# A change to a kernel

A Trainium2 kernel in raw Bass. Each change is traced through the code before it is run; then its result is given, and at the end why.

## The inputs

From the reference program:

~~~python
D_MODEL = 1024
BATCH = 1
SEQ = 512
DEPTH = 2
N_MIXERS = 4
F32 = jnp.float32
ROPE_THETA = 10000.0
DEEPNORM_ALPHA = (2.0 * DEPTH) ** 0.25
DEEPNORM_BETA = (8.0 * DEPTH) ** -0.25
LN_EPS = 1e-5
NEG_INF = -1e30
D_FF = ((8 * D_MODEL + 3 * 256 - 1) // (3 * 256)) * 256
RWKV_HEAD_DIM = 64
RWKV_HEADS = D_MODEL // RWKV_HEAD_DIM
RWKV_LORA_DECAY = 64
RWKV_LORA_ICLR = 64
RWKV_LORA_GATE = 128
RWKV_GN_EPS = 64e-5
GDN_HEAD_DIM = 128
GDN_HEADS = D_MODEL // GDN_HEAD_DIM
GDN_CONV = 4
GDN_CHUNK = 64
GDN_QKV = 3 * GDN_HEADS * GDN_HEAD_DIM
GDN_PROJ = 4 * GDN_HEADS * GDN_HEAD_DIM + 2 * GDN_HEADS
DIFF_HEADS = 8
DIFF_HEAD_DIM = D_MODEL // (2 * DIFF_HEADS)
ATTN_Q_BLOCK = 128
SWA_HEAD_DIM = 64
SWA_Q_HEADS = D_MODEL // SWA_HEAD_DIM
SWA_KV_HEADS = SWA_Q_HEADS // 8
SWA_WINDOW = 128
SWA_QKV = (SWA_Q_HEADS + 2 * SWA_KV_HEADS) * SWA_HEAD_DIM
N_MIXERS_2 = 2
SSD_D_INNER = 2 * D_MODEL
SSD_HEAD_DIM = 64
SSD_N_HEADS = SSD_D_INNER // SSD_HEAD_DIM
SSD_N_GROUPS = 4
def setup_inputs(seed=0):
    out = dict(first_inputs(seed))
    for name, value in second_inputs(seed + 1).items():
        if name != "x":
            out[name + "_2"] = value
    return out
def setup_inputs(seed=0):
    import zlib
    import numpy as np
    out = dict(_drawn_inputs(seed))
    spreads = {}
    factors = {'rwkv_w1': 5.496,
     'rwkv_w2': 5.271,
     'rwkv_a0': 3.896,
     'rwkv_gn_g': 6.497,
     'rwkv_gn_b': 7.539,
     'gdn_norm_g': 6.526,
     'ssd_conv_b_2': 3.652,
     'ssd_d_2': 8.0,
     'ssd_norm_w_2': 4.989,
     'moe_b_router_group_2': 8.0,
     'moe_b_router_expert_2': 8.0}
    for name, (base, spread) in spreads.items():
        noise = np.random.default_rng([zlib.crc32(name.encode()), seed]).standard_normal(out[name].shape)
        drawn = base * np.exp(spread * noise) if base else spread * noise
        out[name] = jnp.asarray(drawn.astype(out[name].dtype))
    for name, factor in factors.items():
        out[name] = (out[name] * factor).astype(out[name].dtype)
    return out
~~~

## The kernel

This version passes the check below. Parts that the changes do not touch are left out, as marked.

~~~python
import concourse.bass as bass
import numpy as np
from concourse import mybir
from concourse.alu_op_type import AluOpType as ALU
from contextlib import ExitStack
F32 = mybir.dt.float32
I32 = mybir.dt.int32
U32 = mybir.dt.uint32
ACT = mybir.ActivationFunctionType
AX = mybir.AxisListType
P = 128
T = 512
D = 1024
TT = T // P
DK = D // P
BANK = 512
LAYERS = 2
ALPHA = (2.0 * LAYERS) ** 0.25
LN_EPS = 1e-5
D_FF = ((8 * D + 3 * 256 - 1) // (3 * 256)) * 256
FK = D_FF // P
CH = 128
NC = T // CH
A_MU, A_W0, A_A0, A_KK, A_KA, A_RK, A_C = 0, 48, 56, 64, 72, 80, 88
# ... lines 25 to 29 left out
class Stage:
    def __init__(self, nc, name):
        self.nc, self.name, self.stack, self.sems = nc, name, ExitStack(), []
    def sb(self, name, shape, dt=F32):
        return self.stack.enter_context(self.nc.sbuf_tensor(f"{self.name}_{name}", shape, dt))
    def ps(self, name, shape, dt=F32):
        return self.stack.enter_context(self.nc.psum_tensor(f"{self.name}_{name}", shape, dt))
    def sem(self, name):
        s = self.stack.enter_context(self.nc.semaphore(f"{self.name}_{name}"))
        self.sems.append(s)
        return s
    def __enter__(self):
        return self
    def __exit__(self, kind, value, trace):
        if kind is None:
            ids = sorted(s.num for s in self.sems)
            at = 0
            while at < len(ids):
# ... lines 48 to 50 left out
                self.nc.gpsimd.sem_clear(range(ids[at], ids[to] + 1))
                at = to + 1
# ... lines 53 to 55 left out
class Chain:
    def __init__(self, eng, sem, start=0):
        self.eng, self.sem, self.n = eng, sem, start
    def __call__(self, ins):
        self.n = self.n + 1
        ins.then_inc(self.sem, 1)
        self.eng.wait_ge(self.sem, self.n)
def accumulate(nc, out, pairs):
    for i, (lhsT, rhs) in enumerate(pairs):
        last = nc.tensor.matmul(out, lhsT, rhs, start=(i == 0), stop=(i == len(pairs) - 1))
# ... lines 66 to 98 stand in the diff
                step(nc.gpsimd.memset(k.ident[:, :], 0.0))
                step(nc.gpsimd.affine_select(out=k.ident[:, :], in_=k.ident[:, :], compare_op=ALU.not_equal,
                                             fill=1.0, base=0, pattern=[[-1, P]], channel_multiplier=1))
                step(nc.gpsimd.memset(k.causal[:, :, :], 1.0))
                for i, base in enumerate((-1, 0)):
# ... lines 104 to 109 left out
                for lv in range(7):
# ... lines 111 to 113 left out
                    for base, pattern, cm in ((0, [[-2 * b, g], [0, 2 * b]], 1),
                                              (b - 1, [[2 * b, g], [0, 2 * b]], -1),
                                              (-b, [[0, g], [1, 2 * b]], 0)):
                        step(nc.gpsimd.affine_select(out=m, in_=m, compare_op=ALU.is_ge, fill=0.0, base=base,
# ... lines 118 to 220 stand in the diff
        turned, taken_a, taken_d = st.sem("turned"), st.sem("taken_by_act"), st.sem("taken_by_dve")
        with nc.Block() as block:
# ... lines 223 to 233 left out
            def take(eng, half, taken):
                for g in range(half, TT * 2, 2):
                    tt = g // 2
                    eng.wait_ge(turned, g + 1)
                    if scale is None:
                        dst = k.ut[:, half * 4:half * 4 + 4, 1 + tt * P:1 + (tt + 1) * P]
                        src = ps[:, g % 4, :].rearrange("p (m t) -> p m t", m=4)
# ... lines 241 to 254 left out
            def _(act):
                take(act, 0, taken_a)
            @block.vector
            def _(dve):
                take(dve, 1, taken_d)
class Norm:
    def __init__(self, nc, k, st, ga, g, b, turn, out):
        self.nc, self.k, self.ga, self.g, self.b, self.turn, self.out = nc, k, ga, g, b, turn, out
# ... lines 263 to 266 left out
        self.first_done, self.second_done, self.turned, self.taken = (st.sem("first_half_done"), st.sem("second_half_done"),
                                                                      st.sem("turned"), st.sem("taken"))
        self.stored, self.pool_step = st.sem("stored"), st.sem("pool_step")
# ... lines 270 to 303 left out
        step = Chain(pool, self.pool_step)
# ... lines 305 to 336 left out
def project_norm_stage(nc, k, name, h, n_k, w, ga_row, ln_g, ln_b, turn, out):
    RING, PER = 4, 2
    loads = n_k // PER
    HEAD = max(0, loads - RING)
    with Stage(nc, name) as st:
        ring = st.sb("ring", [P, RING, PER, D])
# ... lines 343 to 346 left out
        loaded = [st.sem(f"loaded{i}") for i in range(RING)]
        rows_in, used, made, dstep = st.sem("rows_in"), st.sem("used"), st.sem("made"), st.sem("dve_step")
        wv = w.rearrange("(k p) n -> p k n", p=P)
        with nc.Block() as block:
            @block.sync
            def _(sp):
                for n in range(loads):
                    if n >= RING:
                        sp.wait_ge(used, n - RING + 1)
                    sp.dma_start(ring[:, n % RING, :, :], wv[:, n * PER:(n + 1) * PER, :]).then_inc(loaded[n % RING], 16)
                norm.store(sp)
# ... lines 358 to 382 left out
            def _(act):
                act.dma_start(g[:, :], row_broadcast(ln_g)).then_inc(rows_in, 16)
                act.dma_start(b[:, :], row_broadcast(ln_b)).then_inc(rows_in, 16)
                if ga is not None:
                    act.dma_start(ga[:, :], row_broadcast(ga_row)).then_inc(rows_in, 16)
# ... lines 388 to 393 left out
            def _(dve):
                step = Chain(dve, dstep)
                dve.wait_ge(rows_in, 48 if ga is not None else 32)
                for tt in range(TT):
                    dve.wait_ge(made, tt + 1)
                    norm.vector_tile(step, tt, [y[:, tt, half, :] for half in range(2)])
            @block.gpsimd
# ... lines 401 to 407 stand in the diff
        h = outer.sb("h", [P, FK, T])
        with Stage(nc, f"ffn_in{l}") as st:
# ... lines 410 to 474 stand in the diff
RWKV_DECAY = -float(np.exp(-0.5))
def inverse_stage(nc, k, name, lt, n_items):
    LEVELS = 7
    W = 4 * P
    with Stage(nc, name) as st:
        ltm = st.sb("ltm", [P, 2, 2, W])
        src = st.sb("src", [P, 2, W])
# ... lines 482 to 489 left out
        with nc.Block() as block:
# ... lines 491 to 530 left out
            def _(act):
                with act.Fori(0, N) as i:
# ... lines 533 to 535 left out
                    for lv in range(1, LEVELS):
                        for s in range(2):
                            n = i * (2 * LEVELS) + (2 * lv + s)
                            act.wait_ge(x_made, n + 1)
                            act.activation(lx[:, s, :], px[:, s, :], ACT.Copy).then_inc(x_taken, 1)
            @block.vector
            def _(dve):
                identity = k.ident[:, :].rearrange("p (a t) -> p a t", a=1).to_broadcast([P, 4, P])
                with dve.Fori(0, N) as i:
# ... lines 545 to 558 left out
                    for s in range(2):
                        dve.wait_ge(zt_made, i * (2 * LEVELS - 2) + (2 * (LEVELS - 2) + s + 1))
# ... lines 561 to 567 stand in the diff
        kh = outer.sb("kh", [P, DK, T])
        v = outer.sb("v", [P, TT, D])
        carry = outer.sb("carry", [P, DK, NC])
        bonus = outer.sb("bonus", [P, TT, RWKV_HEADS])
        with Stage(nc, "rwkv_proj") as st:
            CW, RING = 256, 2
            ring = st.sb("ring", [P, RING, DK, CW])
# ... lines 575 to 579 left out
            ps = st.ps("ps", [P, 8, BANK])
            loaded = [st.sem(f"loaded{i}") for i in range(RING)]
            lora_in, mixed, made, taken, dstep = (st.sem("lora_in"), st.sem("mixed"), st.sem("made"), st.sem("taken"),
                                                  st.sem("dve_step"))
            with nc.Block() as block:
                @block.sync
                def _(sp):
                    n = 0
                    for i in range(3):
                        wv = p["w_rkv"][i].rearrange("(k p) n -> p k n", p=P)
# ... lines 590 to 673 left out
                st.sem("dve_step"), st.sem("sq_done"), st.sem("norm_done"), st.sem("cum_done"), st.sem("exp_done"),
# ... lines 675 to 760 left out
        with Stage(nc, "rwkv_rec") as rec:
            ITEMS, GR = NC * 4, 4
# ... lines 763 to 766 left out
            with Stage(nc, "rwkv_low") as st:
                ps = st.ps("ps", [P, 2, 2, BANK])
                zeroed, made, taken = st.sem("zeroed"), st.sem("made"), st.sem("taken")
                with nc.Block() as block:
                    @block.gpsimd
                    def _(pool):
                        nc.gpsimd.memset(lt[:, :, :], 0.0).then_inc(zeroed, 1)
                    @block.tensor
                    def _(pe):
                        for n in range(ITEMS):
# ... lines 777 to 784 left out
                            last.then_inc(made, 1)
                    @block.vector
                    def _(dve):
                        dve.wait_ge(zeroed, 1)
                        for n in range(ITEMS):
                            dve.wait_ge(made, n + 1)
# ... lines 791 to 794 left out
                            last.then_inc(taken, 1)
            inverse_stage(nc, k, "rwkv_inv", lt, ITEMS)
            with Stage(nc, "rwkv_scan") as st:
# ... lines 798 to 802 left out
                ps = st.ps("ps", [P, 8, BANK])
                names = ("zeroed", "ka_made", "ka_taken", "rb_made", "rb_taken", "tok_made", "tok_taken", "rhs_made", "rhs_taken",
# ... lines 805 to 811 stand in the diff
                        nc.gpsimd.memset(ka[:, :, :, :, :, :], 0.0).then_inc(s["zeroed"], 1)
                        nc.gpsimd.memset(state[:, :, :], 0.0).then_inc(s["zeroed"], 1)
                    @block.tensor
                    def _(pe):
                        pe.wait_ge(s["zeroed"], 3)
                        def parts(n):
# ... lines 818 to 826 left out
                        def b_by_queries_and_turned(n):
                            if n >= 1:
                                pe.wait_ge(s["rhs_taken"], n)
                            for side, pair, j, f in parts(n):
                                last = nc.tensor.matmul(ps[:, 2 + side, pair * P:(pair + 1) * P], bh[f, j, chunk(n // GR)],
                                                        ar[f, j, 1, chunk(n // GR)], start=True, stop=True)
                            last.then_inc(s["rb_made"], 1)
                            if n >= 1:
                                pe.wait_ge(s["tok_taken"], n)
                            for pair in range(2):
                                for w, src in enumerate((bh, kh)):
                                    last = nc.tensor.transpose(ps[:, 7, (2 * w + pair) * P:(2 * w + pair + 1) * P],
                                                               src[:, 2 * (n % GR) + pair, chunk(n // GR)], k.ident[:, :])
# ... lines 840 to 842 left out
                        for n in range(ITEMS):
# ... lines 844 to 870 left out
                            for side, pair, j, f in hs:
# ... lines 872 to 874 left out
                                nc.tensor.matmul(out, rb[:, b, q * P:(q + 1) * P], u[:, b, q, :], start=False, stop=False)
                                last = nc.tensor.matmul(out, ar[f, j, 1, chunk(c)], state[f, j, :], start=False, stop=True)
                            last.then_inc(s["y_made"], 1)
                            pe.wait_ge(s["tok_taken"], n + 1)
                            for side, pair, j, f in hs:
                                h, q = 2 * j + side, side * 2 + pair
                                out = ps[f, 6, 256 + pair * HD:256 + (pair + 1) * HD]
# ... lines 882 to 887 stand in the diff
                            act.wait_ge(s["tok_made"], n + 1)
                            act.activation(tok[:, n % 2, :, :], ps[:, 7, :].rearrange("p (a t) -> p a t", a=4), ACT.Copy).then_inc(s["tok_taken"], 1)
                        take_turned(0)
                        for n in range(ITEMS):
                            c, g, b = n // GR, n % GR, n % 2
                            act.wait_ge(s["u_made"], n + 1)
                            act.activation(u[:, b, :, :], ps[:, 6, 0:256].rearrange("p (a t) -> p a t", a=4), ACT.Copy).then_inc(s["u_taken"], 1)
# ... lines 895 to 897 left out
                            for side in range(2):
# ... lines 899 to 904 stand in the diff
                        dve.wait_ge(s["zeroed"], 3)
# ... lines 906 to 912 left out
                        def take_b(n):
                            dve.wait_ge(s["rb_made"], n + 1)
                            for side in range(2):
# ... lines 916 to 921 stand in the diff
                            c, g, b = n // GR, n % GR, n % 2
# ... lines 923 to 933 left out
                            if scale is not None:
# ... lines 935 to 940 stand in the diff
                diff, mix = st.sb("diff", [P, 2, T]), ar[:, :, 0, :]
                sg = st.sb("sg", [P, T])
                gng, gnb = st.sb("gng", [P, D]), st.sb("gnb", [P, D])
# ... lines 944 to 946 left out
                gate = st.ps("gate", [P, 2, BANK])
# ... lines 948 to 955 left out
                rows = lambda ap: ap.rearrange("p (a n) -> p a n", a=1).to_broadcast([P, TT, D])
# ... lines 957 to 1032 left out
def conv_projection_stage(nc, k, name, w_in, col0, n_tiles, dst, taps, tok_w, tok_dst, small_w, small_dst, bias=None):
    CW, RING = 256, 3
    chunks = [w_in[:, col0 + c * CW:col0 + (c + 1) * CW] for c in range(n_tiles * P // CW)]
# ... lines 1036 to 1041 left out
        ring = st.sb("ring", [P, RING, DK, CW])
# ... lines 1043 to 1045 left out
        ps = st.ps("ps", [P, 7, BANK])
        pss = st.ps("pss", [P, TT, NS])
        loaded = [st.sem(f"loaded{i}") for i in range(RING)]
        small_in, made, raw_done, conv_done, silu_done, tok_taken, zeroed, dstep, small_made, small_taken = (
            st.sem(n) for n in ("small_in", "made", "raw_done", "conv_done", "silu_done", "tok_taken", "zeroed", "dve_step",
                                "small_made", "small_taken"))
# ... lines 1052 to 1126 left out
    def __init__(self, st, name, shape):
        self.e = st.sb(f"{name}_e", shape)
        self.abs_done, self.ln_done, self.mid = st.sem("abs_done"), st.sem("ln_done"), st.sem("exp_mid")
    def vector(self, nc, dve, step, x):
        nc.vector.scalar_tensor_tensor(self.e[:, :, :], x, -1.0, x, ALU.mult, ALU.max).then_inc(self.abs_done, 1)
        dve.wait_ge(self.ln_done, 1)
        step(nc.vector.tensor_scalar(x, x, 0.0, None, ALU.max))
        step(nc.vector.tensor_tensor(x, x, self.e[:, :, :], ALU.add))
    def scalar(self, act):
        act.wait_ge(self.abs_done, 1)
        act.activation(self.e[:, :, :], self.e[:, :, :], ACT.Exp, scale=-1.0).then_inc(self.mid, 1)
        act.wait_ge(self.mid, 1)
        act.activation(self.e[:, :, :], self.e[:, :, :], ACT.Ln, bias=1.0).then_inc(self.ln_done, 1)
def transpose_stage(nc, k, name, jobs):
    with Stage(nc, name) as st:
        ps = st.ps("ps", [P, 4, BANK])
        made, taken_a, taken_d = st.sem("made"), st.sem("taken_by_act"), st.sem("taken_by_dve")
# ... lines 1144 to 1153 left out
            def _(act):
                for n in range(0, len(jobs), 2):
                    act.wait_ge(made, n + 1)
                    act.activation(jobs[n][1], ps[:, n % 4, :].rearrange("p (a t) -> p a t", a=4), ACT.Copy).then_inc(taken_a, 1)
            @block.vector
            def _(dve):
                for n in range(1, len(jobs), 2):
                    dve.wait_ge(made, n + 1)
                    nc.vector.tensor_copy(jobs[n][1], ps[:, n % 4, :].rearrange("p (a t) -> p a t", a=4)).then_inc(taken_d, 1)
def gdn_stages(nc, k, a, ga_row, ln_g, ln_b, turn, out):
    H, HW = GDN_HEADS, P
    w_in = a["gdn_w_in"][0]
    with Stage(nc, "gdn") as outer:
# ... lines 1167 to 1189 left out
                    def _(sp):
                        sp.dma_start(dt_row[:, :], row_broadcast(a["gdn_dt_bias"][0])).then_inc(s["rows_in"], 16)
                        sp.dma_start(alog_row[:, :], row_broadcast(a["gdn_a_log"][0])).then_inc(s["rows_in"], 16)
                        sp.wait_ge(s["rows_in"], 32)
# ... lines 1194 to 1247 left out
        with Stage(nc, "gdn_rec") as rec:
            ITEMS = NC * 2
# ... lines 1250 to 1254 left out
                ps = st.ps("ps", [P, 2, 4, BANK])
# ... lines 1256 to 1272 left out
                    def _(act):
                        for n in range(ITEMS):
                            act.wait_ge(s["arg_done"], n + 1)
                            act.activation(dec[:, n % 2, :, :], dec[:, n % 2, :, :], ACT.Exp).then_inc(s["exp_done"], 1)
# ... lines 1277 to 1305 left out
                            nc.vector.tensor_tensor(lt[:, n, :], lt[:, n, :], ps[:, b, 3, :], ALU.mult).then_inc(s["taken"], 1)
# ... lines 1307 to 1311 left out
                ps = st.ps("ps", [P, 6, 4, P])
# ... lines 1313 to 1317 left out
                    def _(pool):
                        nc.gpsimd.memset(state[:, :, :], 0.0).then_inc(s["zeroed"], 1)
# ... lines 1320 to 1404 left out
        rows_in, var_done, root_done, dstep = st.sem("rows_in"), st.sem("var_done"), st.sem("root_done"), st.sem("dve_step")
# ... lines 1406 to 1411 left out
            def _(sp):
                sp.dma_start(gr[:, :], row_broadcast(g_row)).then_inc(rows_in, 16)
                sp.wait_ge(rows_in, 16)
            @block.scalar
            def _(act):
                act.wait_ge(var_done, 1)
                act.activation(ss[:, :], ss[:, :], ACT.Sqrt).then_inc(root_done, 1)
# ... lines 1419 to 1437 left out
    w_in = a["ssd_w_in_2"][0]
# ... lines 1439 to 1457 left out
                sums = st.ps("sums", [P, 2, TT, H])
# ... lines 1459 to 1462 left out
                    def _(sp):
                        sp.dma_start(dt_row[:, :], row_broadcast(a["ssd_dt_bias_2"][0])).then_inc(s["rows_in"], 16)
                        sp.dma_start(alog_row[:, :], row_broadcast(a["ssd_a_log_2"][0])).then_inc(s["rows_in"], 16)
                        sp.dma_start(d_row[:, :], row_broadcast(a["ssd_d_2"][0])).then_inc(s["rows_in"], 16)
                        sp.wait_ge(s["rows_in"], 48)
# ... lines 1468 to 1502 left out
                ps = st.ps("ps", [P, 6, BANK])
# ... lines 1504 to 1558 left out
                    def _(act):
                        for n in range(NC * G):
                            act.wait_ge(s["arg_done"], n + 1)
                            act.activation(dec[:, n % 2, :, :], dec[:, n % 2, :, :], ACT.Exp).then_inc(s["exp_done"], 1)
# ... lines 1563 to 1610 left out
def attention_stages(nc, k, a, ln_g, ln_b, turn, out):
# ... lines 1612 to 1614 left out
    with Stage(nc, "att") as outer:
# ... lines 1616 to 1624 left out
                loaded, dstep, ready, done = st.sem("loaded"), st.sem("dve_step"), st.sem("ready"), st.sem("done")
# ... lines 1626 to 1633 left out
                    def _(sp):
                        sp.dma_start(pos_i[:, :], a["positions_2"][0].rearrange("(j r) -> j r", r=R)).then_inc(loaded, 16)
                        sp.wait_ge(loaded, 16)
# ... lines 1637 to 1657 left out
                    def _(act):
                        act.wait_ge(ready, 1)
                        act.activation(sin[:, :, :], sin[:, :, :], ACT.Sin).then_inc(done, 1)
                        act.activation(cos[:, :, :], cos[:, :, :], ACT.Sin).then_inc(done, 1)
            with Stage(nc, "att_proj") as st:
                RING, CB = 2, 3 * G
                ring = st.sb("ring", [P, RING, DK, HB])
                t1, t2 = st.sb("t1", [P, 2, H, ROPE_HALF]), st.sb("t2", [P, 2, H, ROPE_HALF])
                ps = st.ps("ps", [P, 8, BANK])
                loaded = [st.sem(f"loaded{i}") for i in range(RING)]
                made, taken, dstep = st.sem("made"), st.sem("taken"), st.sem("dve_step")
                with nc.Block() as block:
                    @block.sync
                    def _(sp):
                        for n in range(CB):
                            if n >= RING:
                                sp.wait_ge(made, R * (n - RING + 1))
                            sp.dma_start(ring[:, n % RING, :, :], w_qkv[:, n * HB:(n + 1) * HB].rearrange("(k p) n -> p k n", p=P)).then_inc(loaded[n % RING], 16)
# ... lines 1676 to 1711 left out
        with Stage(nc, "att_core") as st:
# ... lines 1713 to 1725 left out
            ITEMS = R * H
# ... lines 1727 to 1905 left out
                def _(act):
                    act.wait_ge(s["exp_asked"], 1)
                    act.activation(eg[:, :, :], eg[:, :, :], ACT.Exp).then_inc(s["exp_done"], 1)
                    act.wait_ge(s["exp_asked"], 2)
                    act.activation(ew[:, :], ew[:, :], ACT.Exp).then_inc(s["exp_done"], 1)
# ... lines 1911 to 2009 left out
                              st.ps("py", [P, 2, HALF]))
            x_in, gu_in, d_in, stored = ([st.sem(f"{n}{b}") for b in range(2)] for n in ("x_in", "gu_in", "d_in", "stored"))
# ... lines 2012 to 2100 left out
                def _(pool):
                    more = pairs_after_first(pool)
                    for b in range(2):
                        pool.wait_ge(stored[b], 32 * more + 32)
# ... lines 2105 to 2113 left out
                        nc.vector.tensor_tensor(h[:, b, :], hs[:, b, :], pg[:, b, 1, 0:HH], ALU.mult).then_inc(s["h_done"], 1)
# ... lines 2115 to 2131 left out
                def _(sp):
                    sp.dma_start(g[:, :], row_broadcast(a["ln_g_2"][l, 1])).then_inc(rows_in, 16)
                    sp.dma_start(b[:, :], row_broadcast(a["ln_b_2"][l, 1])).then_inc(rows_in, 16)
                    norm.store(sp)
# ... lines 2136 to 2144 left out
                def _(pe):
                    for tt in range(TT if turn is not None else 0):
                        if tt >= 2:
                            pe.wait_ge(norm.taken, (tt - 1) * 2)
                        norm.tensor_tile(pe, tt, ps[:, tt % 2, :, :])
                @block.scalar
                def _(act):
                    for tt in range(TT):
                        norm.scalar_tile(act, tt)
                        norm.take(act, tt, ps[:, tt % 2, :, :])
# ... lines 2155 to 2163 left out
def program(nc, a, out):
    ga_dram = nc.dram_tensor("ga_rows", (LAYERS, 2, D), F32).ap()
    r8 = lambda v: v.rearrange("(t p) -> t p", p=P)
    with ExitStack() as stack:
        sb = lambda name, shape, dt=F32: stack.enter_context(nc.sbuf_tensor(name, shape, dt))
        k = Kept()
        k.x = sb("x_tok", [P, TT, D])
        k.ut = sb("ut", [P, DK, T + 1])
        k.ident, k.ones, k.per_head = sb("ident", [P, P]), sb("ones", [P, P]), sb("per_head", [P, P])
# ... lines 2173 to 2194 stand in the diff
        moe_stages(nc, k, a, 1, *after(7))
class Kept:
# ... lines 2197 to 2213 left out
~~~

## The check

Each version is built for the chip and then run in the instruction-level simulator with its race detector on. The run must end, and the outputs must be finite and agree with the reference within bounds. A version can fail by a data race, a semaphore race, a deadlock, NaN or inf, wrong values, a read of memory that it has not written, or a refusal by the build. The simulator fills memory that was never written with NaN and refuses most reads of bytes that still belong to an earlier tile.

## Change 1, to the kernel above

~~~diff
--- before.py
+++ after.py
@@ -66,33 +66,142 @@
     return last
 def row_broadcast(ap):
     return ap.rearrange("(a n) -> a n", a=1).to_broadcast([P, ap.shape[0]])
-def constants_stage(nc, k, tables, x):
+class Ada:
+    CW = 512
+    CHUNKS = 6 * D // CW
+    ROW = (4, 5, 10, 11)
+    def __init__(self, nc, k, st, ada_w, ada_b, ga_dram, chunks, sums, per=4):
+        self.nc, self.k, self.ga_dram, self.chunks, self.sums = nc, k, ga_dram, chunks, sums
+        self.half = self.CW // 2
+        self.w = [ada_w[l].rearrange("(k p) n -> p k n", p=P) for l in range(LAYERS)]
+        self.b = ada_b
+        self.per, self.parts = per, DK // per
+        self.ring = st.sb("ada_ring", [P, 2, per, self.CW])
+        self.acc, self.bias, self.row = st.sb("ada_acc", [P, self.CW]), st.sb("ada_bias", [P, self.CW]), st.sb("ada_row", [1, self.CW])
+        self.loaded = [st.sem(f"ada_loaded{i}") for i in range(2)]
+        self.bias_in, self.zeroed, self.freed, self.step_done = (st.sem("ada_bias_in"), st.sem("ada_zeroed"), st.sem("ada_freed"),
+                                                                 st.sem("ada_step"))
+        self.acc_done, self.summed, self.taken, self.stored = (st.sem("ada_acc_done"), st.sem("ada_summed"), st.sem("ada_taken"),
+                                                               st.sem("ada_stored"))
+        self.rows = 0
+        self.steps = 0
+    def load(self, sp, n):
+        l, c = self.chunks[n]
+        cols = slice(c * self.CW, (c + 1) * self.CW)
+        if n:
+            sp.wait_ge(self.acc_done, n)
+        else:
+            sp.wait_ge(self.zeroed, 1)
+        sp.dma_start(self.bias[0:1, :], self.b[l:l + 1, cols]).then_inc(self.bias_in, 16)
+        for i in range(self.parts):
+            at = n * self.parts + i
+            if at >= 2:
+                sp.wait_ge(self.freed, at - 1)
+            sp.dma_start(self.ring[:, at % 2, :, :], self.w[l][:, i * self.per:(i + 1) * self.per, cols]).then_inc(self.loaded[at % 2], 16)
+    def clear(self, dve):
+        self.nc.vector.memset(self.bias[:, :], 0.0).then_inc(self.zeroed, 1)
+    def vector(self, dve, n):
+        nc = self.nc
+        dve.wait_ge(self.bias_in, 16 * (n + 1))
+        if n:
+            dve.wait_ge(self.summed, n)
+        for i in range(self.parts):
+            at = n * self.parts + i
+            dve.wait_ge(self.loaded[at % 2], 16 * (at // 2 + 1))
+            for q in range(self.per):
+                kt = i * self.per + q
+                ins = nc.vector.scalar_tensor_tensor(self.acc[:, :], self.ring[:, at % 2, q, :], self.k.cond[:, kt:kt + 1],
+                                                     self.acc[:, :] if kt else self.bias[:, :], ALU.mult, ALU.add)
+                if kt < DK - 1:
+                    ins.then_inc(self.step_done, 1)
+                    self.steps += 1
+                    dve.wait_ge(self.step_done, self.steps)
+                else:
+                    ins.then_inc(self.acc_done, 1)
+                    dve.wait_ge(self.acc_done, n + 1)
+            dve.sem_inc(self.freed, 1)
+    def tensor(self, pe, n):
+        nc = self.nc
+        pe.wait_ge(self.acc_done, n + 1)
+        if n:
+            pe.wait_ge(self.taken, n)
+        if self.chunks[n][1] in self.ROW:
+            for i, s in enumerate(self.sums):
+                last = nc.tensor.matmul(s[0:1, 0:self.half], self.k.ones[:, 0:1], self.acc[:, i * self.half:(i + 1) * self.half],
+                                        start=True, stop=True)
+        else:
+            for m in range(self.CW // P):
+                last = nc.tensor.matmul(self.sums[0][:, m:m + 1], self.acc[:, m * P:(m + 1) * P], self.k.ones[:, 0:1], start=True, stop=True)
+        last.then_inc(self.summed, 1)
+    def scalar(self, act, n):
+        l, c = self.chunks[n]
+        act.wait_ge(self.summed, n + 1)
+        if c in self.ROW:
+            if self.rows:
+                act.wait_ge(self.stored, 16 * self.rows)
+            for i, s in enumerate(self.sums):
+                last = act.activation(self.row[0:1, i * self.half:(i + 1) * self.half], s[0:1, 0:self.half], ACT.Copy, bias=1.0)
+            last.then_inc(self.taken, 1)
+            act.wait_ge(self.taken, n + 1)
+            at = (c % 2) * self.CW
+            act.dma_start(self.ga_dram[l, c // 6, at:at + self.CW].rearrange("(a n) -> a n", a=1), self.row[0:1, :]).then_inc(self.stored, 16)
+            self.rows += 1
+        else:
+            part = (c // 6) * 2 + (c % 6) // 2
+            act.activation(self.k.modc[:, l, part, (c % 2) * 4:(c % 2) * 4 + 4], self.sums[0][:, 0:4], ACT.Copy,
+                           bias=float(part % 2)).then_inc(self.taken, 1)
+    def end(self, act):
+        if self.rows:
+            act.wait_ge(self.stored, 16 * self.rows)
+def ada_sums(st):
+    ps = st.ps("ada_sums", [P, BANK])
+    return [ps[:, i * BANK // 2:(i + 1) * BANK // 2] for i in range(2)]
+def start_stage(nc, k, tables, x, ada_w, ada_b, ga_dram, chunks):
     with Stage(nc, "const") as st:
         rows = [st.sb(f"rows{i}", [P, P]) for i in range(3)]
+        sig = st.sb("sig", [P, DK])
         turned = st.ps("turned", [P, 3, BANK])
-        loaded, ready, turned_done = st.sem("loaded"), st.sem("pool_step"), st.sem("turned_done")
-        ones_done, copied, x_in = st.sem("ones_done"), st.sem("copied"), st.sem("x_in")
+        ada = Ada(nc, k, st, ada_w, ada_b, ga_dram, chunks, ada_sums(st))
+        loaded = [st.sem(f"loaded{i}") for i in range(3)]
+        ready, turned_done = st.sem("pool_step"), st.sem("turned_done")
+        ones_done, copied, x_in, sig_done, cond_done = (st.sem("ones_done"), st.sem("copied"), st.sem("x_in"), st.sem("sig_done"),
+                                                        st.sem("cond_done"))
         with nc.Block() as block:
             @block.sync
             def _(sp):
-                n = 0
                 for i, parts in enumerate(tables):
                     at = 0
                     for part in parts:
-                        sp.dma_start(rows[i][at:at + part.shape[0], :], part).then_inc(loaded, 16)
+                        sp.dma_start(rows[i][at:at + part.shape[0], :], part).then_inc(loaded[i], 16)
                         at += part.shape[0]
-                        n += 1
+                    if i == 0:
+                        ada.load(sp, 0)
+                for n in range(1, len(chunks)):
+                    ada.load(sp, n)
                 sp.dma_start(k.x[:, :, :], x.rearrange("(t p) n -> p t n", p=P)).then_inc(x_in, 16)
-                sp.wait_ge(loaded, 16 * n)
                 sp.wait_ge(x_in, 16)
             @block.vector
             def _(dve):
+                ada.clear(dve)
                 nc.vector.memset(k.ones[:, :], 1.0).then_inc(ones_done, 1)
                 nc.vector.memset(k.ut[:, :, 0:1], 0.0).then_inc(ones_done, 1)
                 for i, (dst, parts) in enumerate(zip((k.cola, k.colb, k.colc), tables)):
                     n = sum(p.shape[0] for p in parts)
                     dve.wait_ge(turned_done, i + 1)
                     nc.vector.tensor_copy(dst[:, 0:n], turned[:, i, 0:n]).then_inc(copied, 1)
+                    if i == 0:
+                        dve.wait_ge(sig_done, 1)
+                        nc.vector.tensor_tensor(k.cond[:, :], sig[:, :], k.cola[:, A_C:A_C + DK], ALU.mult).then_inc(cond_done, 1)
+                        dve.wait_ge(cond_done, 1)
+                for n in range(len(chunks)):
+                    ada.vector(dve, n)
+            @block.scalar
+            def _(act):
+                act.wait_ge(copied, 1)
+                act.activation(sig[:, :], k.cola[:, A_C:A_C + DK], ACT.Sigmoid).then_inc(sig_done, 1)
+                for n in range(len(chunks)):
+                    ada.scalar(act, n)
+                ada.end(act)
             @block.gpsimd
             def _(pool):
                 step = Chain(pool, ready)
@@ -118,103 +227,14 @@
                                                      pattern=pattern, channel_multiplier=cm))
             @block.tensor
             def _(pe):
-                n = 0
                 pe.wait_ge(ready, 2)
                 for i, parts in enumerate(tables):
-                    pe.wait_ge(loaded, 16 * sum(len(t) for t in tables))
+                    pe.wait_ge(loaded[i], 16 * len(parts))
                     n = sum(p.shape[0] for p in parts)
                     nc.tensor.transpose(turned[:, i, 0:n], rows[i][0:n, :], k.ident[0:n, 0:n]).then_inc(turned_done, 1)
-def ada_stage(nc, k, ada_w, ada_b, ga_dram):
-    CW = 512
-    CHUNKS = 6 * D // CW
-    RING = 3
-    with Stage(nc, "ada") as st:
-        ring = st.sb("ring", [P, RING, DK, CW])
-        bias = st.sb("bias", [P, 6 * D])
-        acc = st.sb("acc", [P, 2, CW])
-        cond = st.sb("cond", [P, DK])
-        sig = st.sb("sig", [P, DK])
-        gate = st.sb("gate", [1, 2, CW])
-        sums = st.ps("sums", [P, 2, BANK])
-        loaded = [st.sem(f"loaded{i}") for i in range(RING)]
-        bias_in, freed, cond_done, zeroed = st.sem("bias_in"), st.sem("freed"), st.sem("cond_done"), st.sem("zeroed")
-        acc_done, summed, taken, stored, dstep = (st.sem("acc_done"), st.sem("summed"), st.sem("taken"),
-                                                  st.sem("stored"), st.sem("dve_step"))
-        bias_used = st.sem("bias_used")
-        ROW = (4, 5, 10, 11)
-        with nc.Block() as block:
-            @block.sync
-            def _(sp):
-                sp.wait_ge(zeroed, 1)
-                for l in range(LAYERS):
-                    if l:
-                        sp.wait_ge(bias_used, l)
-                    sp.dma_start(bias[0:1, :], ada_b[l:l + 1, :]).then_inc(bias_in, 16)
-                    w = ada_w[l].rearrange("(k p) n -> p k n", p=P)
-                    for c in range(CHUNKS):
-                        n = l * CHUNKS + c
-                        if n >= RING:
-                            sp.wait_ge(freed, n - RING + 1)
-                        sp.dma_start(ring[:, n % RING, :, :], w[:, :, c * CW:(c + 1) * CW]).then_inc(loaded[n % RING], 16)
-            @block.scalar
-            def _(act):
-                act.activation(sig[:, :], k.cola[:, A_C:A_C + DK], ACT.Sigmoid).then_inc(cond_done, 1)
-                act.wait_ge(cond_done, 1)
-                r = 0
-                for l in range(LAYERS):
-                    for c in range(CHUNKS):
-                        n = l * CHUNKS + c
-                        act.wait_ge(summed, n + 1)
-                        if c in ROW:
-                            if r:
-                                act.wait_ge(stored, 16 * r)
-                            act.activation(gate[0:1, r % 2, :], sums[0:1, n % 2, :], ACT.Copy, bias=1.0).then_inc(taken, 1)
-                            act.wait_ge(taken, n + 1)
-                            act.dma_start(ga_dram[l, c // 6, (c % 2) * CW:(c % 2 + 1) * CW].rearrange("(a n) -> a n", a=1),
-                                          gate[0:1, r % 2, :]).then_inc(stored, 16)
-                            r += 1
-                        else:
-                            part = (c // 6) * 2 + (c % 6) // 2
-                            act.activation(k.modc[:, l, part, (c % 2) * 4:(c % 2) * 4 + 4], sums[:, n % 2, 0:4],
-                                           ACT.Copy, bias=float(part % 2)).then_inc(taken, 1)
-                act.wait_ge(stored, 16 * r)
-            @block.vector
-            def _(dve):
-                nc.vector.memset(bias[:, :], 0.0).then_inc(zeroed, 1)
-                step = Chain(dve, dstep)
-                dve.wait_ge(cond_done, 1)
-                step(nc.vector.tensor_tensor(cond[:, :], sig[:, :], k.cola[:, A_C:A_C + DK], ALU.mult))
-                for l in range(LAYERS):
-                    dve.wait_ge(bias_in, 16 * (l + 1))
-                    for c in range(CHUNKS):
-                        n = l * CHUNKS + c
-                        a = acc[:, n % 2, :]
-                        if n >= 2:
-                            dve.wait_ge(summed, n - 1)
-                        dve.wait_ge(loaded[n % RING], 16 * (n // RING + 1))
-                        for kt in range(DK):
-                            src = bias[:, c * CW:(c + 1) * CW] if kt == 0 else a
-                            ins = nc.vector.scalar_tensor_tensor(a, ring[:, n % RING, kt, :], cond[:, kt:kt + 1], src,
-                                                                 ALU.mult, ALU.add)
-                            if kt < DK - 1:
-                                step(ins)
-                        ins.then_inc(acc_done, 1)
-                        dve.wait_ge(acc_done, n + 1)
-                        dve.sem_inc(freed, 1)
-                    dve.sem_inc(bias_used, 1)
-            @block.tensor
-            def _(pe):
-                for n in range(LAYERS * CHUNKS):
-                    pe.wait_ge(acc_done, n + 1)
-                    if n >= 2:
-                        pe.wait_ge(taken, n - 1)
-                    if n % CHUNKS in ROW:
-                        last = nc.tensor.matmul(sums[0:1, n % 2, :], k.ones[:, 0:1], acc[:, n % 2, :], start=True, stop=True)
-                    else:
-                        for m in range(4):
-                            last = nc.tensor.matmul(sums[:, n % 2, m:m + 1], acc[:, n % 2, m * P:(m + 1) * P],
-                                                    k.ones[:, 0:1], start=True, stop=True)
-                    last.then_inc(summed, 1)
+                pe.wait_ge(ones_done, 2)
+                for n in range(len(chunks)):
+                    ada.tensor(pe, n)
 def turn_stage(nc, k, name, scale=None, shift=None):
     with Stage(nc, name) as st:
         ps = st.ps("ps", [P, 4, BANK])
@@ -401,7 +421,7 @@
             def _(pool):
                 pool.wait_ge(rows_in, 48 if ga is not None else 32)
                 norm.pool(pool)
-def ffn_stages(nc, k, l, w_in, w_out, ga_row, ln_g, ln_b, turn, out):
+def ffn_stages(nc, k, l, w_in, w_out, ga_row, ln_g, ln_b, turn, out, ada_args):
     CW = 256
     CHUNKS = D_FF // CW
     with Stage(nc, f"ffn{l}") as outer:
@@ -410,65 +430,60 @@
             ring = st.sb("ring", [P, 2, 2, DK, CW])
             act_out = st.sb("act_out", [P, 2, T])
             ps = st.ps("ps", [P, 2, 2, BANK])
+            adas = len(ada_args[-1])
+            ada = Ada(nc, k, st, *ada_args, ada_sums(st)) if adas else None
             loaded = [st.sem(f"loaded{i}") for i in range(2)]
             made, silu_done, h_done = st.sem("made"), st.sem("silu_done"), st.sem("h_done")
             wv = w_in.rearrange("(k p) (two n) -> p two k n", p=P, two=2)
             with nc.Block() as block:
                 @block.sync
                 def _(sp):
-                    def load(c, slot):
+                    for c in range(CHUNKS):
+                        slot = c % 2
+                        if c >= 2:
+                            sp.wait_ge(made, 2 * (c - 1))
                         for side in range(2):
-                            sp.dma_start(ring[:, slot, side, :, :], wv[:, side, :, bass.ds(c * CW, CW)]).then_inc(loaded[slot], 16)
-                    load(0, 0)
-                    load(1, 1)
-                    with sp.Fori(1, CHUNKS // 2) as i:
-                        for slot in range(2):
-                            sp.wait_ge(made, 4 * i + 2 * slot - 2)
-                            load(2 * i + slot, slot)
-                    sp.wait_ge(made, 2 * (CHUNKS - 2))
-                    load(CHUNKS - 1, 0)
+                            sp.dma_start(ring[:, slot, side, :, :], wv[:, side, :, c * CW:(c + 1) * CW]).then_inc(loaded[slot], 16)
+                @block.gpsimd
+                def _(pool):
+                    for n in range(adas):
+                        ada.load(pool, n)
                 @block.tensor
                 def _(pe):
-                    def tile(f, slot, m, first=False):
-                        if not first:
+                    for f in range(FK):
+                        c, m = f // 2, f % 2
+                        if m == 0:
+                            pe.wait_ge(loaded[c % 2], 32 * (c // 2 + 1))
+                        if f >= 2:
                             pe.wait_ge(h_done, f - 1)
                         for side in range(2):
                             last = accumulate(nc, ps[:, m, side, :],
-                                              [(ring[:, slot, side, kk, m * P:(m + 1) * P], k.ut[:, kk, 1:T + 1]) for kk in range(DK)])
+                                              [(ring[:, c % 2, side, kk, m * P:(m + 1) * P], k.ut[:, kk, 1:T + 1]) for kk in range(DK)])
                         last.then_inc(made, 1)
-                    def chunk(c, slot, first=False):
-                        for m in range(2):
-                            tile(2 * c + m, slot, m, first)
-                    pe.wait_ge(loaded[0], 32)
-                    chunk(0, 0, True)
-                    pe.wait_ge(loaded[1], 32)
-                    chunk(1, 1)
-                    with pe.Fori(1, CHUNKS // 2) as i:
-                        for slot in range(2):
-                            pe.wait_ge(loaded[slot], 32 * i + 32)
-                            chunk(2 * i + slot, slot)
-                    pe.wait_ge(loaded[0], 32 * (CHUNKS // 2 + 1))
-                    chunk(CHUNKS - 1, 0)
+                        if 1 <= f <= adas:
+                            ada.tensor(pe, f - 1)
                 @block.scalar
                 def _(act):
-                    def tile(f, m, first=False):
-                        if not first:
+                    for f in range(FK):
+                        m = f % 2
+                        if f >= 2:
                             act.wait_ge(h_done, f - 1)
                         act.wait_ge(made, f + 1)
                         act.activation(act_out[:, m, :], ps[:, m, 0, :], ACT.Silu).then_inc(silu_done, 1)
-                    tile(0, 0, True)
-                    tile(1, 1, True)
-                    with act.Fori(1, FK // 2) as i:
-                        for m in range(2):
-                            tile(2 * i + m, m)
+                        if 1 <= f <= adas:
+                            ada.scalar(act, f - 1)
+                    if adas:
+                        ada.end(act)
                 @block.vector
                 def _(dve):
-                    with dve.Fori(0, FK // 2) as i:
-                        for m in range(2):
-                            f = 2 * i + m
-                            dve.wait_ge(silu_done, f + 1)
-                            nc.vector.tensor_tensor(h[:, bass.ds(f, 1), :], act_out[:, m:m + 1, :], ps[:, m, 1:2, :],
-                                                    ALU.mult).then_inc(h_done, 1)
+                    if adas:
+                        ada.clear(dve)
+                    for f in range(FK):
+                        m = f % 2
+                        dve.wait_ge(silu_done, f + 1)
+                        nc.vector.tensor_tensor(h[:, f, :], act_out[:, m, :], ps[:, m, 1, :], ALU.mult).then_inc(h_done, 1)
+                        if f < adas:
+                            ada.vector(dve, f)
         project_norm_stage(nc, k, f"ffn_out{l}", h, FK, w_out, ga_row, ln_g, ln_b, turn, out)
 RWKV_HEADS, HD = 16, 64
 RWKV_GN_EPS = 64e-5
@@ -561,7 +576,7 @@
                         nc.vector.tensor_tensor(lt[:, bass.ds(2 * i + s, 1), :], tt_[:, s:s + 1, :], pzt[:, s:s + 1, :],
                                                 ALU.add).then_inc(joined, 1)
                     dve.wait_ge(joined, (2 * LEVELS + 2) * i + (2 * LEVELS + 2))
-def rwkv_stages(nc, k, p, ga_row, ln_g, ln_b, gn_g_row, gn_b_row, turn, out):
+def rwkv_stages(nc, k, p, ga_row, ln_g, ln_b, gn_g_row, gn_b_row, turn, out, ada_args):
     with Stage(nc, "rwkv") as outer:
         ar = outer.sb("ar", [P, DK, 2, T])
         bh = outer.sb("bh", [P, DK, T])
@@ -805,7 +820,13 @@
                          "u_made", "u_taken", "y_made", "y_taken", "s_made", "s_taken", "dve_step")
                 s = {n: st.sem(n) for n in names}
                 p2 = lambda ap: ap.rearrange("p (h n) -> p h n", h=2)
+                adas = len(ada_args[-1])
+                ada = Ada(nc, k, st, *ada_args, [ps[:, 4 + i, 256:512] for i in range(2)], per=2)
                 with nc.Block() as block:
+                    @block.sync
+                    def _(sp):
+                        for n in range(adas):
+                            ada.load(sp, n)
                     @block.gpsimd
                     def _(pool):
                         nc.gpsimd.memset(rb[:, :, :], 0.0).then_inc(s["zeroed"], 1)
@@ -882,6 +903,8 @@
                                 nc.tensor.matmul(out, tok[:, b, pair, f], u[:, b, q, :], start=True, stop=False)
                                 last = nc.tensor.matmul(out, tok[:, b, 2 + pair, f], v[:, c, h * HD:(h + 1) * HD], start=False, stop=True)
                             last.then_inc(s["s_made"], 1)
+                            if 1 <= n <= adas:
+                                ada.tensor(pe, n - 1)
                     @block.scalar
                     def _(act):
                         def take_turned(n):
@@ -899,6 +922,9 @@
                                 dst = y[:, c, g * 256:(g + 1) * 256].rearrange("p (a s n) -> p s a n", a=2, s=2)[:, side, :, :]
                                 last = act.activation(dst, p2(ps[:, 4 + side, 0:2 * HD]), ACT.Copy)
                             last.then_inc(s["y_taken"], 1)
+                            if 1 <= n <= adas:
+                                ada.scalar(act, n - 1)
+                        ada.end(act)
                     @block.vector
                     def _(dve):
                         step = Chain(dve, s["dve_step"])
@@ -916,6 +942,7 @@
                                 last = nc.vector.copy_predicated(p2(rb[:, n % 2, side * 2 * P:(side + 1) * 2 * P]),
                                                                  mask[:, 1:2, :].to_broadcast([P, 2, P]), p2(ps[:, 2 + side, 0:2 * P]))
                             last.then_inc(s["rb_taken"], 1)
+                        ada.clear(dve)
                         take_keys(0)
                         take_b(0)
                         for n in range(ITEMS):
@@ -935,6 +962,8 @@
                                 nc.vector.tensor_tensor(sl, sl, scale, ALU.mult).then_inc(s["s_taken"], 1)
                             else:
                                 nc.vector.tensor_copy(sl, sl).then_inc(s["s_taken"], 1)
+                            if n < adas:
+                                ada.vector(dve, n)
             with Stage(nc, "rwkv_out") as st:
                 CWG = 2
                 g1, g2 = st.sb("g1", [P, DK, P]), st.sb("g2", [P, D])
@@ -2173,22 +2202,25 @@
         k.causal, k.level = sb("causal", [P, 2, P]), sb("level", [P, 7, P])
         k.cola, k.colb, k.colc = sb("cola", [P, A_ROWS]), sb("colb", [P, CONV * QKV_TILES]), sb("colc", [P, 5 * SSD_TILES])
         k.modc = sb("modc", [P, LAYERS, 4, DK])
+        k.cond = sb("cond", [P, DK])
         table_a = [a["rwkv_mu"][0].rearrange("i (t p) -> (i t) p", p=P)] + [r8(a[n][0]) for n in ("rwkv_w0", "rwkv_a0", "rwkv_k_k", "rwkv_k_a")] \
             + [a["rwkv_r_k"][0].rearrange("(t a) n -> t (a n)", a=2), a["c"].rearrange("a (t p) -> (a t) p", p=P)]
         table_b = [a["gdn_conv"][0].rearrange("k (t p) -> (k t) p", p=P)]
         table_c = [a["ssd_conv_w_2"][0].rearrange("k (t p) -> (k t) p", p=P), r8(a["ssd_conv_b_2"][0])]
-        constants_stage(nc, k, [table_a, table_b, table_c], a["x"][0])
-        ada_stage(nc, k, a["ada_w"], a["ada_b"], ga_dram)
+        ada = lambda chunks: (a["ada_w"], a["ada_b"], ga_dram, chunks)
+        start_stage(nc, k, [table_a, table_b, table_c], a["x"][0], *ada([(0, c) for c in range(4)]))
         mod = lambda l, part: k.modc[:, l, part, :]
         turns = [(mod(l, 2 * i + 1), mod(l, 2 * i)) for l in range(LAYERS) for i in range(2)] + 4 * [(None, None)]
         def after(n):
             return (turns[n + 1], None) if n + 1 < len(turns) else (None, out[0])
         turn_stage(nc, k, "turn0", *turns[0])
         p = {n: a["rwkv_" + n][0] for n in ("w_rkv", "w1", "w2", "a1", "a2", "g1", "g2", "w_out")}
-        rwkv_stages(nc, k, p, ga_dram[0, 0], a["ln_g"][0, 0], a["ln_b"][0, 0], a["rwkv_gn_g"][0], a["rwkv_gn_b"][0], *after(0))
-        ffn_stages(nc, k, 0, a["ffn_w_in"][0], a["ffn_w_out"][0], ga_dram[0, 1], a["ln_g"][0, 1], a["ln_b"][0, 1], *after(1))
+        rwkv_stages(nc, k, p, ga_dram[0, 0], a["ln_g"][0, 0], a["ln_b"][0, 0], a["rwkv_gn_g"][0], a["rwkv_gn_b"][0], *after(0),
+                    ada([(0, c) for c in range(4, 10)]))
+        ffn_stages(nc, k, 0, a["ffn_w_in"][0], a["ffn_w_out"][0], ga_dram[0, 1], a["ln_g"][0, 1], a["ln_b"][0, 1], *after(1),
+                   ada([(0, c) for c in (10, 11)] + [(1, c) for c in range(Ada.CHUNKS)]))
         gdn_stages(nc, k, a, ga_dram[1, 0], a["ln_g"][1, 0], a["ln_b"][1, 0], *after(2))
-        ffn_stages(nc, k, 1, a["ffn_w_in"][1], a["ffn_w_out"][1], ga_dram[1, 1], a["ln_g"][1, 1], a["ln_b"][1, 1], *after(3))
+        ffn_stages(nc, k, 1, a["ffn_w_in"][1], a["ffn_w_out"][1], ga_dram[1, 1], a["ln_g"][1, 1], a["ln_b"][1, 1], *after(3), ada([]))
         ssd_stages(nc, k, a, a["ln_g_2"][0, 0], a["ln_b_2"][0, 0], *after(4))
         moe_stages(nc, k, a, 0, *after(5))
         attention_stages(nc, k, a, a["ln_g_2"][1, 0], a["ln_b_2"][1, 0], *after(6))
~~~

### Trace

1. The hunks, in order.
- New class `Ada`: SBUF `ada_ring`, `ada_acc`, `ada_bias`, `ada_row`; semaphores `loaded[0..1]`, `bias_in`, `zeroed`, `freed`, `step_done`, `acc_done`, `summed`, `taken`, `stored`; PSUM views `sums`.
- `start_stage` replaces `constants_stage` and `ada_stage`: one `loaded` per table, `sig`, `k.cond`, a fresh bank from `ada_sums`, chunks (0,0) to (0,3).
- `ffn_in`: the `Fori` loops are unrolled; Ada loads move to the Pool queue; a fresh bank beside the four of `ps`.
- `rwkv_scan`: Ada with `per=2` and `sums = ps[:, 4 + i, 256:512]`, which lie in banks 4 and 5 of the scan's own `ps`.
- `program`: `k.cond`; chunks split 4, 6, 14, 0.

2. Ada's ring, `per=4`, `parts=2`. `at = 2n + i`, slot `at % 2`. Load `at=2` waits `freed >= 1`, raised after part 0. `dve.sem_inc(self.freed, 1)` is a sequencer step, but it follows `dve.wait_ge(self.step_done, self.steps)` or `dve.wait_ge(self.acc_done, n + 1)` on the part's last reader. The vector side waits `loaded[at % 2] >= 16 * (at // 2 + 1)`: 16, 16, 32, 32, and the next DMA on that slot needs `freed` first. With `per=2`, `parts=4`, chunk 5 runs `at` 20 to 23 and waits 176, 176, 192, 192, equal to the loads issued per slot. The ring is closed.

3. `bias` and `acc`. The bias DMA waits `zeroed >= 1` or `acc_done >= n`; the read at `kt=0` waits `bias_in >= 16 * (n + 1)`. The single `acc` is rewritten after `summed >= n`. `row` is rewritten after `stored >= 16 * rows`. All three reuses have their wait.

4. `start_stage`. Can the SP order deadlock? SP issues table 0, then `ada.load(sp, 0)`, which needs only `zeroed`, DVE's first instruction, and no `freed` (`at` 0, 1). Tables 1 and 2 follow, then `ada.load(sp, 1)` waits `acc_done >= 1`, which needs the three copies, which need only the tables already issued. No cycle. ACT reads `k.cola` after `copied >= 1`; at that point DVE stands at `sig_done`, so only copy 0 can have raised it. `k.ones` is read after `ones_done >= 2`. The removed `sp.wait_ge(loaded, 16 * n)` is replaced by PE's waits on all three. PSUM is 3 + 1 banks.

5. `ffn_in`. CHUNKS = 11, FK = 22. `made >= 2 * (c - 1)` gives 2 at c=2 and 18 at c=10, the old values. `loaded[0]` at c=10 needs 192 = 6 × 32. Ada order: DVE does h(f), then `vector(f)` needing `summed >= f`; PE does tile f, then `tensor(f-1)` needing `acc_done >= f` and `taken >= f - 1`; ACT does silu(f), then `scalar(f-1)`. Each wait points to a lower trip. Chunk 10, a ROW chunk, writes both halves of one bank, and `taken` rides on the second activation; PE returns to the bank only after `taken`. `adas` = 14 ≤ 21, so every chunk is reached.

6. Consumers. `turn0` uses parts 0, 1 from chunks 0 to 3. `ga_dram[0, 0]` comes from chunks 4, 5 and parts 2, 3 from chunks 6 to 9, all in the scan, before the projection. `ffn_in0` makes `ga_dram[0, 1]` and layer 1. `ada.end` waits for the stores. Each value is written a stage before its read.

7. Scan liveness. ITEMS = 16, `adas` = 6. PE after `s_made(n)` waits `acc_done >= n`, from `ada.vector(dve, n-1)` at the end of DVE trip n-1, which needs `summed >= n-1` from PE trip n-1. ACT after `y_taken(n)` waits `summed >= n`, which PE gives after `s_made(n)`. The wait `tok_taken >= n + 1` before it points to `take_turned`, first called before ACT's loop; its later call is in lines left out.

8. Banks 4 and 5 in the scan. Who else uses them? ACT reads `p2(ps[:, 4 + side, 0:2 * HD])`, columns 0:128, for `y`, and raises `y_taken` on the last read. Ada writes columns 256:512 of the same banks. The Trainium skill, "PSUM — Partial Sum Buffer", states that two engines on one bank and quadrant collide even at disjoint columns, so the guard must be by bank.

9. Trip n=1 on PE. The y matmuls end with `last.then_inc(s["y_made"], 1)`. Then come `pe.wait_ge(s["tok_taken"], n + 1)`, the state matmuls into bank 6, `s_made`, and `ada.tensor(pe, 0)`. Its only wait is `acc_done >= 1`, since `if n:` skips `taken`. Chunk (0,4) is a ROW chunk: it writes `ps[0:1, 4, 256:512]` and `ps[0:1, 5, 256:512]`, quadrant 0.

10. Trip n=1 on ACT. It copies `u` after `u_made >= 2`, passes three left-out lines, then reads banks 4 and 5 and raises `y_taken` to 2. Does any PE wait between `y_made` and Ada's write depend on these reads? `acc_done >= 1` comes from DVE trip 0, which ends without needing anything of `y` in trip 1. `tok_taken >= 2` would order them only if `take_turned(1)` were issued after the reads of trip 1; after those reads the printed lines hold only `y_taken` and `ada.scalar`. So `tok_taken` reaches 2 earlier. The reads must follow the y matmuls, and between `y_made` and `ada.tensor` PE's lines are printed in full, with no wait on `y_taken`. ACT's reads of banks 4 and 5 and Ada's matmuls both follow the y matmuls and are unordered.

11. Later trips. At n=2, `ada.tensor(pe, 1)` waits `taken >= 1`, raised by `ada.scalar(act, 0)` in ACT trip 1, before the `y` reads of trip 2, so the gap repeats; from n=3 to n=6 the writes go to `ps[:, 4, 256:260]` on all quadrants. A second gap is possible: `ada.scalar(act, n-1)` reads bank 4 after `y_taken(n)` has been raised, so a PE wait on `y_taken` in trip n+1 does not by itself cover that read. PE's waits there are in lines left out.

12. Values. Ada's `start=True` clears written-bits of banks 4 and 5, but the y groups have ended with `stop=True` in PE program order, so no open sum printed here is broken. Whether columns 256:512 hold other live data is in lines left out. SBUF growth in the scan is 8 + 2 + 2 + 2 = 14 KiB; the stage total cannot be formed.

13. Weighing. `start_stage` and both `ffn_in` stages close on printed waits, and no cycle was found in the printed lines. A refusal for space is possible but not shown. The missing order of step 10 holds on every schedule, and is met at scan trip 1, before the gap of step 11. The forecast is a PSUM bank conflict between Ada's matmul and ACT's read of banks 4 and 5.

Verdict before the run: it fails with a data race (chance of passing: 17 in 100).

### Result

The version failed with a data race.

~~~text
PsumBankConflict: PSUM bank conflict (core 0): Activation READ(rwkv_scan_ps) and the earlier PE WRITE(rwkv_scan_ps) both use PSUM bank 4, partitions 0-31, and nothing orders them: the earlier instruction is PE instruction #1696 and engine Activation is only synchronized with PE instructions through #1687.
Prior Instruction I-2512 :  PE Matmult wait:S[rwkv_scan_ada_acc_done]>=1 out=[dt.float32@rwkv_scan_ps_set+2304:[[4096, 1], [1, 256]]] in=[dt.float32@rwkv_scan_ada_acc_set:[[512, 128], [1, 256]], dt.float32@ones_set:[[128, 128], [1, 1]]] start_tensor_calc=True stop_tensor_calc=True tile_size=(128, 32) tile_position=(0, 0) 
Current Instruction I-3311 : ACT Activation wait:S[rwkv_scan_y_made]>=2 out=[dt.float32@rwkv_rec_y_set+256:[[4096, 128], [128, 2], [1, 64]]] in=[dt.float32@rwkv_scan_ps_set+2048:[[4096, 128], [1, 128]], 0, 1, 0] func=ActivationFunctionType.Copy 
~~~

## Trying a fix

Step 10 of the trace found this fault. PE #1687 ends the y matmuls, eight state matmuls follow, and I-2512 is #1696, `ada.tensor(pe, 0)`, waiting only `rwkv_scan_ada_acc_done` >= 1. I-3311 reads bank 4 on `y_made` >= 2. PE needs `y_taken`; the patch adds `ada.taken` in case step 11's second gap is real.

~~~diff
--- before.py
+++ after.py
@@ -905,5 +905,7 @@
                             last.then_inc(s["s_made"], 1)
                             if 1 <= n <= adas:
+                                pe.wait_ge(s["y_taken"], n + 1)
                                 ada.tensor(pe, n - 1)
+                                pe.wait_ge(ada.taken, n)
                     @block.scalar
                     def _(act):
~~~

PE enters banks 4 and 5 for Ada only after the y reads of its trip, and leaves only after Ada's own reads. ACT stands unsynchronized past #1687 when it reads y, so it needs nothing PE issues after the new wait; of PE, `ada.scalar` needs only `summed`, already queued. No cycle shows. The remaining risk is hidden use of columns 256:512, or a later fault such as space or values in `ffn_in`. Chance of passing: 85 in 100.

The patched version stopped with an error in the simulator.

~~~text
RuntimeError: Attempt to update semaphore #209 ssd_scan_cb_made but it's being used by a software dma
~~~

### A second try, on top of the first

The bank conflict no longer shows; another fault does. The simulator refuses an ordinary update of semaphore #209, now `ssd_scan_cb_made`, because a software DMA is using it. Stage semaphores are scoped and their numbers reused. Change 1 put Ada's loads in `ffn_in` on Pool with `ada.load(pool, n)`, so `ada_bias_in` and both `ada_loaded` are raised by software-generated DMAs. `Stage.__exit__` issues `sem_clear`, but the message shows a claim outliving it. That #209 was one of these three is likely, as the allocation is not printed. No other printed line issues a DMA from Pool. The repair must issue these loads from a hardware queue. SP already does so in the scan. Placing all of them before or after the weight loads would deadlock, so they must be interleaved.

~~~diff
--- before.py
+++ after.py
@@ -445,8 +445,6 @@
                         for side in range(2):
                             sp.dma_start(ring[:, slot, side, :, :], wv[:, side, :, c * CW:(c + 1) * CW]).then_inc(loaded[slot], 16)
-                @block.gpsimd
-                def _(pool):
-                    for n in range(adas):
-                        ada.load(pool, n)
+                        for n in range(max(0, 2 * c - 2), min(adas, 2 * c)):
+                            ada.load(sp, n)
                 @block.tensor
                 def _(pe):
~~~

After weight chunk c, SP issues Ada chunks 2c-2 and 2c-1. The latter needs `ada.vector` of 2c-2, hence tile 2c-2, whose weights are in chunk c-1. Weight chunk c needs tiles through 2c-3, which need Ada chunks through 2c-5, already issued. All 14 are out by c=7, and `adas` = 0 issues none. The new risk is SP order, which closes; a hidden Pool DMA elsewhere could still claim #209. Chance of passing: 83 in 100.

The patched version passed the check.

The run confirms both patches together; the patched version was not run on a chip. They cure the bank fault. The `ada.taken` wait was tested by no run alone. Placed right after `ada.tensor`, it also gives up the overlap of ACT's sum reads with later PE work outside banks 4 and 5; a wait before PE's next write to bank 4 or 5 would suffice. The left-out lines may place that write before the next y matmuls. Moving the loads gives up Ada's separate Pool queue. The second try says that the repair must use a hardware queue; that is too strong. Keeping the loads on Pool, with semaphores held for the whole kernel and used by nothing else, is another candidate, which was not run. Which semaphore held #209 stays unproven.

## Why change 1 failed

The rule comes from the Trainium skill, "PSUM — Partial Sum Buffer": two engines on one bank and quadrant need an order even at disjoint columns. Before the change, no printed PE write entered bank 4 between `y_made` and `y_taken`.

The second fault was hidden by the first. The Trainium skill, "DMA: Bandwidth & Descriptors", has a DMA issued from Pool generated in software, and asks that a semaphore be dedicated to DMA. Change 1 put Ada's `ffn_in` loads on Pool with stage-scoped semaphores, whose numbers later stages reuse. With those loads on SP the refusal is gone. Their semaphores are still scoped to the stage, so the patch removes the software DMA and not the reuse. The refusal is the simulator's, and no message shows what a chip would do with such a semaphore.

By the PSUM page a chip is harmed when the two accesses overlap in time: status 1004 and mostly wrong reads (not run).

The trace in hindsight. Step 10 decided it, on the bank rule of step 8. A false statement, in step 5: "Each wait points to a lower trip". `summed >= f` is raised in PE's own trip f, by `ada.tensor(pe, f - 1)`; no cycle follows from it. Steps 1 and 5 saw Ada's loads move to the Pool queue or checked that stage's waits, but did not ask what a software DMA does to a semaphore reused later, and the second fault lay there. Step 10 inferred the place of `take_turned(1)` from left-out lines. Step 7, the second gap of step 11 and the live-data doubt of step 12 also rested on left-out lines. The build accepted the kernel, which settles the space doubt of steps 12 and 13. The patched version passed with the sums still in columns 256:512, so nothing the check tests was spoiled there. The possible second gap was not reported for the failing version.

To carry over. When a change puts a new matmul output in spare columns of a PSUM bank that another engine already reads or writes, check that waits, direct or through other engines, order that access and the new write, and also the new output's reader and the bank's next write. Disjoint columns in the same quadrant do not replace either order. When a change moves a DMA to the Pool queue, check also whether its semaphore's number is reused by a later stage.
